# A change to a kernel

A Trainium2 kernel in Tile. Each change is traced through the code before it is run; then its result is given, and at the end why.

## The inputs

From the reference program:

~~~python
D_MODEL = 2048
BATCH = 1
SEQ = 512
DEPTH = 1
DEC_BATCH = 8
DEC_SEQ = 4
PAST_LEN = 1024
PAGE_SIZE = 128
N_BRANCH = 4
BRANCH_W = D_MODEL // N_BRANCH
CHUNK = 128
A_GROUPS = 4
A_GDIM = BRANCH_W // A_GROUPS
CONV_W = 31
H_C = 4
HD = BRANCH_W // H_C
Q_BLOCK = 128
FORGET_BIAS = 3.0
N_MEM = 256
H_M = 4
HD_M = BRANCH_W // H_M
IN_COLS = 12 * BRANCH_W + H_C + N_BRANCH * D_MODEL
ALPHA = (2 * DEPTH) ** 0.25
BETA = (8 * DEPTH) ** -0.25
LN_EPS = 1e-5
kernel_name = 'hybrid_gated_fox_gmlp_conv_step'
_first_inputs = setup_inputs
_narrow_inputs = setup_inputs
~~~

The reference program's inputs, by name, type and shape:

~~~text
x_prompt: float32 [1, 512, 2048]
x_sample: float32 [8, 4, 2048]
mem_prompt: float32 [1, 256, 2048]
cache_k: float32 [1, 80, 128, 4, 128]
cache_v: float32 [1, 80, 128, 4, 128]
cache_logf: float32 [1, 80, 128, 4]
cache_mem_k: float32 [1, 8, 256, 4, 128]
cache_mem_v: float32 [1, 8, 256, 4, 128]
state_conv: float32 [1, 8, 30, 512]
page_table: int32 [8, 8]
w_in: float32 [1, 2048, 14340]
w_mem_k: float32 [1, 2048, 512]
w_mem_v: float32 [1, 2048, 512]
ln_v_g: float32 [1, 512]
ln_v_b: float32 [1, 512]
w_s: float32 [1, 4, 128, 128]
b_s: float32 [1, 4, 128]
w_dw: float32 [1, 31, 512]
b_dw: float32 [1, 512]
ln_c_g: float32 [1, 512]
ln_c_b: float32 [1, 512]
w_pw: float32 [1, 512, 512]
b_pw: float32 [1, 512]
b_f: float32 [1, 4]
w_branch: float32 [1, 4, 512, 2048]
w_out: float32 [1, 2048, 2048]
ln_g: float32 [1, 2048]
ln_b: float32 [1, 2048]
~~~

## The kernel

This version passes the check below. Parts that the changes do not touch are left out, as marked.

~~~python
from contextlib import ExitStack
import concourse.bass as bass
import concourse.tile as tile
from concourse import mybir
from concourse._compat import with_exitstack
F32 = mybir.dt.float32
F32R = mybir.dt.float32r
I32 = mybir.dt.int32
AF = mybir.ActivationFunctionType
ALU = mybir.AluOpType
AX = mybir.AxisListType
D = 2048
BW = 512
KT = D // 128
HALF = 272
# ... lines 16 to 26 left out
class Side:
# ... lines 28 to 31 left out
    def add(self, gen, chain):
        self.q[chain].append(gen)
        return gen
    def vector(self, n):
        for _ in range(n):
            if self.vec and next(self.vec, self) is self:
                self.vec = None
    def later(self, f):
        self.post.append(f)
    def flush(self):
        while self.post:
            self.post.pop(0)()
    def _run(self, c):
        try:
            return next(self.q[c][0])
        except StopIteration:
            self.q[c].pop(0)
    def step(self, n):
        n = list(n)
        for i in range(max(n)):
            for c in range(2):
                if i < n[c] and self.q[c] and self._run(c):
                    n[c] = 0
    def finish(self, *gens):
        for g in gens:
            for c in range(2):
                while g in self.q[c]:
                    self._run(c)
                    self.flush()
class Piece:
    def __init__(self, **kw):
        self.steps = (2, 1)
# ... lines 64 to 69 stand in the diff
    nc = tc.nc
    V, S, G, T, SP = nc.vector, nc.scalar, nc.gpsimd, nc.tensor, nc.sync
    const = ctx.enter_context(tc.tile_pool(name="const", bufs=1))
    big = ctx.enter_context(tc.tile_pool(name="big", bufs=1))
    acc_p = ctx.enter_context(tc.tile_pool(name="acc", bufs=4, space=bass.MemoryType.PSUM))
    dram = ctx.enter_context(tc.tile_pool(name="dram", bufs=1, space=bass.MemoryType.DRAM))
    ps_p = ctx.enter_context(tc.tile_pool(name="ps", bufs=4, space=bass.MemoryType.PSUM))
    cnt = [0]
    def nm(p):
        cnt[0] += 1
        return f"{p}{cnt[0]}"
    def slot(shape, dt=F32, n="slot"):
        return big.tile(shape, dt, tag="slot", bufs=18, name=nm(n))
    def kt_t(shape, dt=F32, n="kt"):
        return big.tile(shape, dt, tag="kt", bufs=3, name=nm(n))
    def s2(shape, dt=F32, n="s2"):
        return big.tile(shape, dt, tag="s2", bufs=5, name=nm(n))
    def st(shape, dt=F32, n="st"):
        return big.tile(shape, dt, tag="st", bufs=8, name=nm(n))
    def ps():
        return ps_p.tile([128, 512], F32, tag="ps", name=nm("ps"))
    def accb():
        return acc_p.tile([128, 512], F32, tag="acc", name=nm("acc"))
# ... lines 93 to 95 left out
    w_branch = I["w_branch"][0]
# ... lines 97 to 105 left out
    side = Side()
# ... lines 107 to 119 left out
    def tri(out, n, sign, op, fill):
        G.affine_select(out=out, in_=out, pattern=[[sign, n]], base=0, channel_multiplier=-sign,
                        compare_op=op, fill=fill)
    def consts_first():
        G.memset(ident, 0.0)
        G.affine_select(out=ident, in_=ident, pattern=[[-1, 128]], base=0, channel_multiplier=1,
                        compare_op=ALU.not_equal, fill=1.0)
    def consts_rest():
        pf = st([128, 1], n="pf")
        G.iota(pf, pattern=[[0, 1]], base=0, channel_multiplier=1, allow_small_or_imprecise_dtypes=True)
        G.dma_start(out=idx, in_=I["page_table"].rearrange("b g -> (b g)").partition_broadcast(128))
        G.memset(eps, EPS)
        V.memset(bf8, 0.0)
        G.dma_start(out=bf8[0:4], in_=I["b_f"].rearrange("o h -> h o"))
        G.memset(blku, 1.0)
        tri(blku, 32, 1, ALU.is_ge, 0.0)
        G.affine_select(out=blku, in_=blku, pattern=[[-4, 8], [0, 4]], base=0, channel_multiplier=1,
                        compare_op=ALU.is_ge, fill=0.0)
        V.tensor_copy(out=expd.rearrange("p (h y) -> p h y", h=4), in_=blku.unsqueeze(1).to_broadcast([32, 4, 32]))
        V.tensor_reduce(out=mhead, in_=ident.rearrange("p (h y) -> p h y", h=4), axis=AX.X, op=ALU.add)
        V.memset(ncr.bitcast(F32), 0.0)
        V.tensor_scalar(out=idx, in0=idx, scalar1=128.0, scalar2=pf, op0=ALU.mult, op1=ALU.add)
# ... lines 142 to 144 left out
    def t_mnew():
        for _ in range(6):
# ... lines 147 to 149 left out
        V.tensor_scalar(out=mnew, in0=b[:, 0:32], scalar1=-1.0, scalar2=-NEG, op0=ALU.add, op1=ALU.mult)
        yield
    def t_cconv():
        w = s2([124, 128], n="wdwr")
        G.dma_start(out=w, in_=I["w_dw"][0].rearrange("j (c p) -> (j c) p", p=128))
        c = s2([16, 128], n="cstr")
        for i, k in enumerate(("b_dw", "ln_c_g", "ln_c_b", "b_pw")):
            G.dma_start(out=c[4 * i:4 * i + 4], in_=I[k].rearrange("o (c p) -> (o c) p", p=128))
        for _ in range(4):
# ... lines 159 to 163 left out
        V.tensor_copy(out=t[:, 0:124], in_=b[:, 0:124])
        V.tensor_copy(out=t[:, 124:140], in_=b[:, 128:144])
# ... lines 166 to 170 left out
    def x_load(kg):
        a = slot([128, 4, 512], n="xr")
        xraw[kg] = a
        if kg:
            SP.dma_start(out=a, in_=xp[:, kg * 512:(kg + 1) * 512].rearrange("(j p) c -> p j c", p=128))
            return
        for p in pieces[0:2]:
            p.raw = big.tile([128, 2, 256], F32, tag="raw", bufs=5, name=nm("raw"))
        for k in range(4):
            SP.dma_start(out=a[:, :, k * 128:(k + 1) * 128],
                         in_=xp[:, k * 128:(k + 1) * 128].rearrange("(j p) c -> p j c", p=128))
            SP.dma_start(out=pieces[k // 2].raw[:, k % 2], in_=w_in[k * 128:(k + 1) * 128, Q_C:Q_C + 256])
    def xs_load(kg):
        xsraw[kg] = kt_t([16, 2, 512], n="xsr")
        SP.dma_start(out=xsraw[kg], in_=xs[:, kg * 512:(kg + 1) * 512].rearrange("(j p) c -> p j c", p=16))
    def split(hi, lo, src):
        S.activation(out=hi, in_=src, func=AF.Copy)
        V.tensor_tensor(out=lo, in0=src, in1=hi.bitcast(F32), op=ALU.subtract)
# ... lines 189 to 191 left out
    def x_make(kg, k):
        a, b = xraw[kg], xsraw[kg]
        if k == 0:
            xhl[kg] = (slot([128, 4, 2, HALF], F32R, n="xh"), slot([128, 4, 2, HALF], F32R, n="xl"))
        h, l = xhl[kg]
        for hf in range(2):
# ... lines 198 to 200 left out
            T.transpose(p[:, 256:272], b[:, hf, k * 128:(k + 1) * 128], ident[0:16, 0:16])
            split(h[:, k, hf, :], l[:, k, hf, :], p[:, 0:HALF])
    pieces = []
    def std_load(p):
        p.raw = big.tile([128, 2, 256], F32, tag="raw", bufs=5, name=nm("raw"))
        SP.dma_start(out=p.raw, in_=p.src.rearrange("(k p) c -> p k c", p=128))
    def std_conv(p):
        p.w = big.tile([128, 2, 2, 256], F32R, tag="whl", bufs=4, name=nm("whl"))
        split_later(p.w[:, 0], p.w[:, 1], p.raw)
    def mm_k(p, mv, c, k):
        if p.first and k == 0:
            p.st[c] = [accb() for _ in p.parts]
        for wp, mp in ((0, 0), (0, 1), (1, 0)):
            for i, (lo, hi) in enumerate(p.parts):
                T.matmul(out=p.st[c][i][:, 0:hi - lo], lhsT=p.w[:, wp, k, c * 128:(c + 1) * 128],
                         rhs=mv[mp][:, p.k0 + k, lo:hi],
                         start=(p.first or (c, i) == p.fresh) and k == 0 and wp == 0 and mp == 0,
                         stop=p.last and k == 1 and wp == 1, skip_group_check=p.fresh is not None)
    def std_mm(p):
        mv = p.mov()
# ... lines 221 to 226 stand in the diff
            for k in range(2):
                mm_k(p, mv, c, k)
            side.flush()
        if p.last:
            p.later = evac_col(p, 0)
    def evac_col(p, c):
        return [p.fn(c, i, p.st[c][i][:, 0:hi - lo]) for i, (lo, hi) in enumerate(p.parts)]
    def std_evac(p):
        for f in p.later + evac_col(p, 1):
            if f:
                f()
    def add_pair(src, movs, fn, done=None, parts=((0, HALF), (HALF, 2 * HALF)), steps=(2, 1), after=None):
        s = {}
        n = 2 * len(movs)
        for g in range(n):
            p = Piece(src=src[g * 256:(g + 1) * 256], mov=movs[g // 2], k0=2 * (g % 2), first=g == 0, last=g == n - 1,
                      st=s, fn=fn, load=std_load, conv=std_conv, mm=std_mm, parts=parts, steps=steps)
            if after and g % 2:
                p.after = after[g // 2]
            if p.last:
                def ev(p=p):
                    std_evac(p)
                    if done:
                        done()
                p.evac = ev
            pieces.append(p)
    sx = {}
    XSEL = {"P1": (0, 0), "P2": (1, 0), "P4": (1, 1)}
    SSEL = {"P5": 0, "P6": 1, "P7": 2, "P3": 3}
    def t_sx(kgs):
        for kg in kgs:
            sx[kg] = (slot([128, 2, 4, HALF], F32R, n="sh"), slot([128, 2, 4, HALF], F32R, n="sl"))
            (h11, h12, h21, h22), (l11, l12, l21, l22) = [
                [t.bitcast(F32).rearrange("p (j k) x t -> p j k x t", k=2)[:, :, k, x] for x in range(2) for k in range(2)]
                for t in xhl[kg]]
            tmp = kt_t([128, 2, 2, HALF], n="sxt")
            t1, t2 = tmp[:, 0], tmp[:, 1]
            for o, a, b, op, i in ((t1, h21, h22, ALU.add, None), (t2, l21, l22, ALU.add, None), (t1, t1, t2, ALU.add, 0),
                                   (t1, t1, h11, ALU.subtract, None), (t1, t1, l11, ALU.subtract, 1),
                                   (t1, h12, t1, ALU.subtract, None), (t1, t1, l12, ALU.add, 3),
                                   (t2, h11, h21, ALU.subtract, None), (t1, l11, l21, ALU.subtract, None),
                                   (t2, t2, t1, ALU.add, 2)):
                side.later(lambda o=o, a=a, b=b, op=op: V.tensor_tensor(out=o, in0=a, in1=b, op=op))
                yield 1
                if i is not None:
                    side.later(lambda o=o, i=i: split(sx[kg][0][:, :, i], sx[kg][1][:, :, i], o))
                    yield 1
    def s_load(p):
        if p.kind == "P1":
            n = 2 * len(p.kgs)
            for k in range(2):
                for c in range(2):
                    t = p.s["B", k, c] = s2([128, n, 128], n="sw")
                    SP.dma_start(out=t, in_=p.src[0:n * 256, c * 128:(c + 1) * 128]
                                 .rearrange("(i k p) c -> k p i c", k=2, p=128)[k])
    def s_conv(p):
        side.flush()
        b = p.s["B", 0, 0], p.s["B", 0, 1], p.s["B", 1, 0], p.s["B", 1, 1]
        src = {"P1": 0, "P5": 0, "P3": 3, "P6": 3, "P7": 1, "P2": 2, "P4": 2}[p.kind]
        p.w = big.tile([128, 2, 2 * len(p.kgs), 128], F32R, tag="whl", bufs=4, name=nm("whl"))
        split_later(p.w[:, 0], p.w[:, 1], b[src])
        def sub(o, x, y):
            side.later(lambda: V.tensor_tensor(out=b[o], in0=b[x], in1=b[y], op=ALU.subtract))
        if p.kind == "P1":
            sub(0, 1, 0)
        elif p.kind == "P5":
            sub(1, 3, 1)
        elif p.kind == "P3":
            sub(3, 3, 0)
        elif p.kind == "P2":
# ... lines 297 to 302 stand in the diff
            p.st[0], p.st[1] = [b_, a], [c_, d]
            s["gs"] = kt_t([128, 2, 2, HALF], n="gs")
        hf, c = {"P2": (0, 0), "P5": (0, 1), "P3": (0, 1)}.get(p.kind, (1, 0))
        acc = p.st[c][hf][:, 0:HALF]
        n = 2 * len(p.kgs)
        for i in range(n):
            kg, j = p.kgs[i // 2], i % 2
            for wp, mp in ((0, 0), (0, 1), (1, 0)):
                if p.kind in XSEL:
                    k, x = XSEL[p.kind]
                    mv = xhl[kg][mp][:, 2 * j + k, x]
                else:
                    mv = sx[kg][mp][:, j, SSEL[p.kind]]
                T.matmul(out=acc, lhsT=p.w[:, wp, i, :], rhs=mv,
                         start=p.kind in ("P1", "P2", "P5") and i == 0 and wp == 0 and mp == 0,
                         stop=i == n - 1 and wp == 1, skip_group_check=True)
        side.flush()
        gs = s["gs"]
        d = {"P1": gs[:, 0, 0, :], "P5": gs[:, 1, 1, :], "P6": gs[:, 1, 0, :]}.get(p.kind)
        if d is not None:
            S.activation(out=d, in_=acc, func=AF.Copy)
        elif p.kind == "P7":
            V.tensor_tensor(out=gs[:, 1, 1, :], in0=gs[:, 1, 1, :], in1=acc, op=ALU.add)
    def add_strassen(src, movs, fn, kgs, after=()):
        st_, s = {}, {}
        kinds = ("P1", "P5", "P6", "P3", "P7", "P2", "P4")
# ... lines 329 to 334 stand in the diff
        for g in rest:
            p = Piece(src=src[g * 256:(g + 1) * 256], mov=movs[g // 2], k0=2 * (g % 2), first=False, last=g == rest[-1],
                      st=st_, fn=lambda c, i, a: fn(c, i, a, s["gs"][:, c, i, :]), load=std_load, conv=std_conv,
                      mm=std_mm, parts=((0, HALF), (HALF, 2 * HALF)), fresh=(1, 1) if g == rest[0] else ())
# ... lines 339 to 345 stand in the diff
    def flat(hl):
        return [t.rearrange("p k x y -> p k (x y)") for t in hl]
    xmov = [lambda kg=kg: flat(xhl[kg]) for kg in range(4)]
    def add_proj(col, fn, done=None, **kw):
        for m in range(2):
            add_pair(w_in[:, col + m * 256:col + (m + 1) * 256], xmov,
                     lambda c, hf, a, m=m: fn(2 * m + c, hf, a), done if m == 1 else None, **kw)
    def tcols(j):
        return j // 2, (j % 2) * 128
    B = {}
    def blk(n):
        B[n] = slot([128, 4, 2, HALF], n=n)
        return B[n]
    def lazy(n):
        return B[n] if n in B else blk(n)
    tasks = {}
    def ev_qc(c, hf, a):
        S.activation(out=lazy("qc")[:, c, hf, :], in_=a, func=AF.Copy, scale=QS)
    def ev_kc(c, hf, a):
        V.tensor_copy(out=lazy("kc")[:, c, hf, :], in_=a)
    def ev_vc(c, hf, a):
        S.activation(out=lazy("vcT")[:, c, hf, :], in_=a, func=AF.Copy)
    def sample(src):
        sm = s2([128, 4, 32], n="sm")
        G.tensor_copy(out=sm.rearrange("p c (x y) -> p c x y", x=2), in_=src[:, :, :, 256:272])
# ... lines 371 to 380 left out
    def t_kout():
        sm = sample(B["kc"])
        for j in range(5):
# ... lines 384 to 388 left out
            SP.dma_start(out=O["ks"] if j == 4 else O["kp"][j * 128:(j + 1) * 128], in_=s[0:n])
            yield
    def t_vtok():
        v = slot([128, 2176], n="vt")
        B["vt"] = v[:, 0:2048].rearrange("p (j c) -> p j c", j=4)
        B["caus"] = v[:, 2048:2176]
        G.memset(B["caus"], 0.0)
        tri(B["caus"], 128, -1, ALU.is_ge, NEG)
        sm = sample(B["vcT"])
        for j in range(5):
# ... lines 399 to 403 left out
            SP.dma_start(out=O["vs"] if j == 4 else O["vp"][j * 128:(j + 1) * 128], in_=d)
            yield
    def f_load(p):
        p.raw = big.tile([128, 16, 4], F32, tag="raw", bufs=5, name=nm("raw"))
        SP.dma_start(out=p.raw, in_=w_in[:, F_C:F_C + 4].rearrange("(k p) c -> p k c", p=128))
# ... lines 409 to 411 left out
    def f_mm(p):
        p.acc = [accb(), accb()]
        for kt in range(KT):
            for mp in range(2):
                for hf in range(2):
                    T.matmul(out=p.acc[hf][0:8, 0:HALF], lhsT=p.w[:, kt, :],
# ... lines 418 to 420 left out
    def f_evac(p):
        zf = kt_t([8, 2, HALF], n="zf")
        for hf in range(2):
            V.tensor_scalar(out=zf[:, hf, :], in0=p.acc[hf][0:8, 0:HALF], scalar1=bf8, scalar2=None, op0=ALU.add)
        tasks["f"] = side.add(t_f(zf), 1)
    def t_f(zf):
        zs = s2([8, 2, 16], n="zs")
        V.tensor_copy(out=zs, in_=zf[:, :, 256:272])
# ... lines 429 to 441 left out
        V.tensor_scalar(out=a, in0=z, scalar1=-1.0, scalar2=None, op0=ALU.mult)
        V.tensor_tensor(out=a, in0=a, in1=z, op=ALU.max)
        S.activation(out=e, in_=a, func=AF.Exp, scale=-1.0)
        V.tensor_scalar(out=u, in0=e, scalar1=1.0, scalar2=None, op0=ALU.add)
        S.activation(out=l, in_=u, func=AF.Ln)
        yield
        V.tensor_scalar(out=m, in0=u, scalar1=1.0, scalar2=None, op0=ALU.is_equal)
        V.tensor_scalar(out=a, in0=u, scalar1=-1.0, scalar2=None, op0=ALU.add)
        V.tensor_tensor(out=a, in0=a, in1=m, op=ALU.add)
        V.reciprocal(out=a, in_=a)
        V.tensor_tensor(out=l, in0=l, in1=a, op=ALU.mult)
        V.tensor_tensor(out=l, in0=l, in1=m, op=ALU.add)
        V.tensor_tensor(out=l, in0=l, in1=e, op=ALU.mult)
        V.tensor_scalar(out=z, in0=z, scalar1=0.0, scalar2=None, op0=ALU.min)
        V.tensor_tensor(out=lf, in0=z, in1=l, op=ALU.subtract)
        SP.dma_start(out=O["lfp"].rearrange("(j p) h -> p j h", p=128), in_=lf[:, 0:4, :])
        SP.dma_start(out=O["lfs"], in_=lf[0:32, 4, :])
        yield
        tt = s2([128, 256], n="tri")
        G.memset(tt, 1.0)
# ... lines 462 to 468 left out
        V.tensor_copy(out=cq.rearrange("p j h -> p (j h)"), in_=b[:, 0:16])
        V.tensor_copy(out=tot.rearrange("p j h -> p (j h)"), in_=b[:, 16:32])
# ... lines 471 to 479 left out
        V.tensor_scalar(out=nt, in0=b[0:4], scalar1=-1.0, scalar2=None, op0=ALU.mult)
        for kh in range(2):
            ni = nt[:, kh * 256:(kh + 1) * 256]
            V.tensor_copy(out=ncr[64 * kh:64 * kh + 4], in_=ni)
            nh = kt_t([4, 256], F32R, n="nh")
# ... lines 485 to 487 left out
    def softmax(P, groups=1):
        nmx = st([128, 2], n="nmx")
        rs = st([128, 2], n="rs")
        V.tensor_reduce(out=nmx[:, 0:groups], in_=P, axis=AX.X, op=ALU.max, negate=True)
        for g in range(groups):
            S.activation(out=P[:, g], in_=P[:, g], func=AF.Exp, bias=nmx[:, g:g + 1], accum_out=rs[:, g:g + 1])
        def scale():
            V.reciprocal(out=rs[:, 0:groups], in_=rs[:, 0:groups])
            for g in range(groups):
                V.tensor_scalar(out=P[:, g], in0=P[:, g], scalar1=rs[:, g:g + 1], scalar2=None, op0=ALU.mult)
        return scale
    def t_attn_c():
        q, k, vt = B["qc"], B["kc"], B["vt"]
# ... lines 501 to 521 left out
        def st_t(h, qt):
            n = (qt + 1) * 128
            P = Ps.pop((h, qt))[0]
# ... lines 525 to 530 left out
        def st_v(h, qt):
            hf, o = tcols(qt)
            PT = PTs.pop((h, qt))
# ... lines 534 to 545 left out
            if 0 <= i - 2 < n:
                st_t(*jobs[i - 2])
                yield
            if i < n:
                st_s(*jobs[i])
                yield
    qscr = {k: dram.tile([32, 512], F32, name="q" + k) for k in ("qc", "qm")}
    S_ = {}
    def t_qtok(k):
        sm = sample(B[k])
        yield
        b = ps()
        tok_major(B[k], 4, b, sm)
        yield
        t = s2([32, 512], n="qt")
        V.tensor_copy(out=t, in_=b[0:32])
        SP.dma_start(out=qscr[k], in_=t)
        if k == "qc":
            side.vec = v_scores()
        yield
# ... lines 566 to 573 stand in the diff
        def load_page(n):
            if n < len(pages):
                k, b, pg, _ = pages[n]
                if k == "qc":
                    gpage(kr[:, n % 2], ck, b, pg)
                else:
                    SP.dma_start(out=kr[:, n % 2], in_=cmk[b, pg * 128:(pg + 1) * 128].rearrange("p h d -> p (h d)"))
        def load_q(i, t):
            if i < len(batches):
                k, b, _ = batches[i]
                r = b * 4 + t
                SP.dma_start(out=qb[:, t], in_=qscr[k][r:r + 1].rearrange("o c -> (o c)").partition_broadcast(128))
        load_page(0)
        for t in range(4):
            load_q(0, t)
        for _ in range(24):
            yield
        for n, (k, b, pg, i) in enumerate(pages):
            if k == "qm" and k not in S_:
                S_[k] = s2([128, 256], n="Lm")
            for t in range(4):
                for h in range(4):
                    o = pg * 128 + h * 32 + b * 4 + t
                    junk = S_["junk"] if "junk" in S_ else S_.setdefault("junk", ct([128, 128], n="junk"))
                    V.tensor_tensor_reduce(out=junk, in0=kr[:, n % 2, h * 128:(h + 1) * 128],
                                           in1=qb[:, t, h * 128:(h + 1) * 128], op0=ALU.mult, op1=ALU.add, scale=1.0,
                                           scalar=0.0, accum_out=S_[k][:, o:o + 1])
# ... lines 601 to 607 left out
            if pg == batches[i][2] - 1:
                done[k] += 1
                if done[k] == 8:
                    tasks["d" + k] = side.add(t_decode(k), 0)
    def t_new():
        while any(tasks["f"] in c for c in side.q):
            yield
        L = S_["qc"]
        prep = kt_t([128, 1088], n="prep")
# ... lines 617 to 619 left out
        V.tensor_tensor(out=t4, in0=b[:, 0:4], in1=mhead, op=ALU.mult)
        V.tensor_reduce(out=cqr, in_=t4, axis=AX.X, op=ALU.add)
        nl = prep[0:32, 0:128]
        V.tensor_scalar(out=nl.rearrange("p (h y) -> p h y", h=4),
                        in0=lf[0:32, 4, :].unsqueeze(2).to_broadcast([32, 4, 32]), scalar1=-1.0, scalar2=None,
                        op0=ALU.mult)
        qn = prep[:, 128:256].rearrange("p (h y) -> p h y", h=4)
        kn = prep[:, 256:384].rearrange("p (h y) -> p h y", h=4)
        for d, sr in ((qn, B["qc"]), (kn, B["kc"])):
# ... lines 629 to 634 left out
        V.scalar_tensor_tensor(out=L[:, NPG * 128:NPG * 128 + 32], in0=b[:, 0:32], scalar=cqr, in1=mnew, op0=ALU.add,
                               op1=ALU.add)
        yield
    def t_bias():
        L = S_["qc"]
        idxl = st([64, 1], I32, n="idxl")
        G.dma_start(out=idxl, in_=I["page_table"].rearrange("b (g o) -> (b g) o", o=1))
        gl = s2([64, 512], n="gl")
        G.indirect_dma_start(out=gl, out_offset=None, in_=clf,
                             in_offset=bass.IndirectOffsetOnAxis(ap=idxl[:, 0:1], axis=0))
        prep = kt_t([128, 1088], n="prep")
        ts = prep[:, 0:256]
        G.memset(ts, 1.0)
        tri(ts[:, 0:128], 128, -1, ALU.is_gt, 0.0)
        for _ in range(3):
# ... lines 650 to 654 left out
        V.tensor_copy(out=lp, in_=b[:, 0:256])
# ... lines 656 to 663 left out
        lv = L[:, 0:NPG * 128].rearrange("p (g y t) -> p g y t", g=NPG, t=4)
        V.tensor_tensor(out=lv, in0=lv,
                        in1=b[:, 0:256].rearrange("p (y g) -> p g y", g=NPG).unsqueeze(3).to_broadcast([128, NPG, 32, 4]),
                        op=ALU.add)
        yield 1
    def t_decode(k):
        q, L = B[k], S_[k]
        fox = k == "qc"
# ... lines 672 to 676 left out
        for kc in range(npg // pc):
            b = ps()
            for pg in range(pc):
                o = (kc * pc + pg) * 128
                T.transpose(b[:, pg * 128:(pg + 1) * 128], L[:, o:o + 128], ident)
            d = L[:, kc * pc * 128:(kc + 1) * pc * 128]
# ... lines 683 to 687 left out
        scale = softmax(L.rearrange("p (g n) -> p g n", g=1))
# ... lines 689 to 693 left out
        def load_v(i):
            if i < len(vo):
                g, pg = vo[i]
                vl[i] = slot([128, 4, 512], n="vr")
# ... lines 698 to 700 left out
                else:
                    SP.dma_start(out=vl[i], in_=cmv[4 * g:4 * g + 4, pg * 128:(pg + 1) * 128]
# ... lines 703 to 705 left out
        PT = (slot if fox else s2)([128, npg, 8, 32], n="PTs")
        G.memset(PT[:, :, :, 16:32], 0.0)
        for kc in range(npg // pc):
            b = ps()
            for pg in range(pc):
                o = (kc * pc + pg) * 128
                T.transpose(b[:, pg * 128:(pg + 1) * 128], L[:, o:o + 128], ident)
# ... lines 713 to 720 left out
        if fox:
            b = ps()
            T.transpose(b[0:32, 0:128], L[:, npg * 128:npg * 128 + 32], ident)
            PnT = s2([64, 8, 32], n="PnT")[32:64]
            G.memset(PnT[:, :, 16:32], 0.0)
# ... lines 726 to 735 left out
        for i, (g, pg) in enumerate(vo):
            if pg == 0:
                ob = ps()
            vr = vl.pop(i)
# ... lines 740 to 752 left out
            for _ in range(2):
# ... lines 754 to 756 left out
    def gpage(dst, src, b, pg):
        j = b * NPG + pg
        G.indirect_dma_start(out=dst, out_offset=None, in_=src,
# ... lines 760 to 763 left out
    def m_load(p):
        p.raw = big.tile([128, 512], F32, tag="raw", bufs=5, name=nm("raw"))
        SP.dma_start(out=p.raw, in_=p.src)
        if p.wi == 0 and p.kt % 2 == 0:
            if p.kt == 0:
                mem["ring"] = slot([128, 4, 2, 256], n="mr")
            t = mem["ring"][:, p.kt // 2 % 4]
            SP.dma_start(out=t, in_=memp[:, p.kt * 128:(p.kt + 2) * 128].rearrange("(j p) c -> p j c", p=128))
            mem["r"] = t
    def m_conv(p):
        p.w = big.tile([128, 2, 512], F32R, tag="whl", bufs=4, name=nm("whl"))
        split_later(p.w[:, 0], p.w[:, 1], p.raw)
        if p.wi == 0 and p.kt % 2 == 0:
            t = mem["ring"][:, p.kt // 2 % 4]
# ... lines 778 to 781 left out
            if p.kt == 0:
                mem["T"] = slot([128, 2, 2, 512], F32R, n="mT")
            m = mem["T"][:, p.kt // 2 % 2]
            split_later(m[:, 0], m[:, 1], b)
    def m_mm(p):
        side.step(p.steps if p.wi == 0 else (0, 0))
# ... lines 788 to 797 left out
    def m_evac(p):
        if p.wi == 0:
            B["mkv"] = slot([128, 2048], n="mkv")
            mem["k"] = [s2([128, 512], n="mk") for _ in range(2)]
            for j in range(2):
                S.activation(out=mem["k"][j], in_=mem["a", 0, j], func=AF.Copy)
                SP.dma_start(out=O["mkp"][j * 128:(j + 1) * 128], in_=mem["k"][j])
        else:
            for j in range(2):
                d = B["mkv"][:, 1024 + j * 512:1024 + (j + 1) * 512]
                V.tensor_copy(out=d, in_=mem["a", 1, j])
                SP.dma_start(out=O["mvp"][j * 128:(j + 1) * 128], in_=d)
# ... lines 810 to 815 left out
            tasks["am"] = side.add(t_attn_m(), 1)
    def t_attn_m():
# ... lines 818 to 828 left out
        def st_t(h, hf):
            P = Ps.pop((h, hf))[0]
# ... lines 831 to 838 left out
        def st_v(h, hf):
            PT = PTs.pop((h, hf))
# ... lines 841 to 853 left out
                st_t(*jobs[i - 2])
                yield
            if i < n:
                st_s(*jobs[i])
                yield
    def ev_gate(n, br, wait=()):
        tmp = {}
        def fn(c, hf, a):
            if br not in B:
                side.finish(*[tasks[t] for t in wait])
                B[br] = (slot([128, 4, 2, HALF], F32R, n="bh"), slot([128, 4, 2, HALF], F32R, n="bl"))
            if c % 2 == 0 and hf == 0:
                tmp[0] = kt_t([128, 2, 2, HALF], n="sg")
            sg = tmp[0][:, c % 2, hf, :]
            S.activation(out=sg, in_=a, func=AF.Sigmoid)
            V.tensor_tensor(out=sg, in0=a, in1=sg, op=ALU.mult)
            def rest():
                V.tensor_tensor(out=sg, in0=sg, in1=B[n][:, c, hf, :], op=ALU.mult)
                split(B[br][0][:, c, hf, :], B[br][1][:, c, hf, :], sg)
# ... lines 873 to 885 stand in the diff
                if not sgs:
                    sgs["gs"] = kt_t([128, 2, 2, HALF], n="gs")
# ... lines 888 to 909 stand in the diff
        S.activation(out=lazy("ua")[:, c, hf, :], in_=a, func=AF.Gelu_apprx_tanh)
    def t_a():
        cA = slot([128, 2176], n="cA")
        wsT = cA[:, 0:512]
        bsb = cA[:, 512:1024].rearrange("p (g t) -> p g t", g=4)
        lng, lnb = cA[:, 1024:1536], cA[:, 1536:2048]
        wsS = cA[0:32, 2048:2176].rearrange("p (g b t) -> p g b t", g=4, b=8)
        SP.dma_start(out=cA[:, 512:1024], in_=I["b_s"].rearrange("o g t -> (o g t)").partition_broadcast(128))
        SP.dma_start(out=lng, in_=I["ln_v_g"][0].partition_broadcast(128))
        SP.dma_start(out=lnb, in_=I["ln_v_b"][0].partition_broadcast(128))
        va = slot([128, 2176], n="vta")
        vt = va[:, 0:2048].rearrange("p (j c) -> p j c", j=4)
        stats = va[:, 2048:2088]
        vs = kt_t([32, 512], n="vsa")
        stt = stats[:, 0:30].rearrange("p (j s) -> p j s", j=5)
        mv = stats[:, 30:40].rearrange("p (j s) -> p j s", j=5)
        V.memset(mv, 1.0)
        rep = va[:, 2088:2120]
        V.tensor_copy(out=rep.rearrange("p (b t) -> p b t", b=8), in_=ident[:, 0:4].unsqueeze(1).to_broadcast([128, 8, 4]))
# ... lines 929 to 938 left out
        SP.dma_start(out=wr, in_=I["w_s"][0].rearrange("g t s -> t g s"))
        G.affine_select(out=wr, in_=wr, pattern=[[0, 4], [-1, 128]], base=0, channel_multiplier=1,
# ... lines 941 to 943 left out
        V.reciprocal(out=rstd, in_=rstd)
        yield
        for j in (4, 0, 1, 2, 3):
            n = 32 if j == 4 else 128
            d = vs if j == 4 else vt[:, j]
            V.scalar_tensor_tensor(out=d, in0=d, scalar=mv[0:n, j, 0:1], in1=lng[0:n], op0=ALU.subtract, op1=ALU.mult)
            V.scalar_tensor_tensor(out=d, in0=d, scalar=rstd[0:n, j:j + 1], in1=lnb[0:n], op0=ALU.mult, op1=ALU.add)
            if j == 4:
                SP.dma_start(out=O["chv"], in_=vs)
# ... lines 953 to 956 left out
        V.tensor_copy(out=wsT, in_=b)
# ... lines 958 to 963 left out
        V.tensor_copy(out=w4, in_=b[0:32, 0:16].rearrange("p (g t) -> p g t", g=4))
        for g in range(4):
            V.tensor_tensor(out=wsS[:, g], in0=w4[:, g].unsqueeze(1).to_broadcast([32, 8, 4]),
                            in1=blku.rearrange("p (b t) -> p b t", b=8), op=ALU.mult)
        yield
        while "ua_done" not in B:
            yield
        u = B["ua"]
        for j in range(4):
# ... lines 973 to 979 left out
            G.tensor_tensor(out=u[:, :, hf, o:o + 128], in0=t, in1=u[:, :, hf, o:o + 128], op=ALU.mult)
# ... lines 981 to 986 left out
        V.tensor_tensor(out=t, in0=b[:, 0:128].rearrange("p (g b t) -> p g b t", g=4, b=8),
                        in1=bsb[:, :, 0:4].unsqueeze(2).to_broadcast([128, 4, 8, 4]), op=ALU.add)
        uv = u[:, :, :, 256:272]
        V.tensor_tensor(out=uv, in0=t.rearrange("p g (x b) t -> p g x (b t)", x=2), in1=uv, op=ALU.mult)
# ... lines 991 to 993 left out
    def ev_bb(c, hf, a):
        if "hb" not in B:
            B["hb"] = slot([128, 4, 542], n="hb")
            V.memset(B["hb"][:, :, 0:30], 0.0)
            B["hs"] = kt_t([128, 4, 8, 34], n="hs")
        sg = s2([128, HALF], n="sb")
        S.activation(out=sg, in_=a, func=AF.Sigmoid)
        ab = B["ab"][:, c, hf, :]
        V.tensor_tensor(out=B["hb"][:, c, 30 + hf * 256:30 + (hf + 1) * 256], in0=ab[:, 0:256], in1=sg[:, 0:256],
                        op=ALU.mult)
        V.tensor_tensor(out=B["hs"][:, c, 4 * hf:4 * hf + 4, 30:34],
                        in0=ab[:, 256:272].rearrange("p (b t) -> p b t", b=4),
                        in1=sg[:, 256:272].rearrange("p (b t) -> p b t", b=4), op=ALU.mult)
    def t_b():
# ... lines 1008 to 1010 left out
        rr = [s2([120, 512], n="scr") for _ in range(2)]
        for g in range(2):
            SP.dma_start(out=rr[g], in_=sc[g * 120:(g + 1) * 120])
# ... lines 1014 to 1029 left out
        SP.dma_start(out=O["cvp"], in_=o)
        yield
        for g in range(2):
# ... lines 1033 to 1039 left out
            SP.dma_start(out=O["cvs"].rearrange("b i c -> (b i) c")[g * 120:(g + 1) * 120], in_=o)
            yield
        y = blk("yb")
        ys = s2([128, 4, 8, 4], n="ys")
        for t in range(4):
            tmp = kt_t([128, 4, 8, 31], n="cvt")
            V.tensor_tensor(out=tmp, in0=hs[:, :, :, t:t + 31],
                            in1=wdw.rearrange("p j c -> p c j").unsqueeze(2).to_broadcast([128, 4, 8, 31]), op=ALU.mult)
            V.tensor_reduce(out=ys[:, :, :, t], in_=tmp, axis=AX.X, op=ALU.add)
            yield
        for c in range(4):
            V.tensor_scalar(out=y[:, c, :, 256:272], in0=ys[:, c].rearrange("p (x b) t -> p x (b t)", x=2),
                            scalar1=cst[:, c:c + 1], scalar2=None, op0=ALU.add)
        yield
        for c in range(4):
            yv = y[:, c, :, 0:256]
            for j in range(31):
                hv = hb[:, c, j:j + 512].rearrange("p (x t) -> p x t", x=2)
                if j == 0:
                    V.tensor_scalar(out=yv, in0=hv, scalar1=wdw[:, 0, c:c + 1], scalar2=cst[:, c:c + 1], op0=ALU.mult,
                                    op1=ALU.add)
# ... lines 1061 to 1069 stand in the diff
            b = ps()
            for c in range(4):
                T.matmul(out=b[32 * c:32 * c + 32, 0:HALF], lhsT=jn[:, 0:32], rhs=src(c), start=True, stop=True)
            t = s2([128, HALF], n="jt")
            S.activation(out=t, in_=b[:, 0:HALF], func=AF.Copy)
            yield
            b = ps()
            T.matmul(out=b[:, 0:HALF], lhsT=jn, rhs=t, start=True, stop=True)
            return b
        rs = []
        for hf in range(2):
            yv = y[:, :, hf, :]
            b = yield from mean(lambda c: y[:, c, hf, :])
            V.tensor_tensor(out=yv, in0=yv, in1=b[:, 0:HALF].unsqueeze(1).to_broadcast([128, 4, HALF]),
                            op=ALU.subtract)
            sq = kt_t([128, 4, HALF], n="sq")
            S.activation(out=sq, in_=yv, func=AF.Square)
            yield
            b = yield from mean(lambda c: sq[:, c, :])
            r = s2([128, HALF], n="rs")
            S.activation(out=r, in_=b[:, 0:HALF], func=AF.Sqrt, bias=eps)
            V.reciprocal(out=r, in_=r)
            rs.append(r)
            yield
        B["yhl"] = (slot([128, 4, 2, HALF], F32R, n="yh"), slot([128, 4, 2, HALF], F32R, n="yl"))
        for hf in range(2):
            yv = y[:, :, hf, :]
            G.tensor_tensor(out=yv, in0=yv, in1=rs[hf].unsqueeze(1).to_broadcast([128, 4, HALF]), op=ALU.mult)
            sg = [None] * 4
            for c in range(5):
                if c < 4:
                    sg[c] = s2([128, HALF], n="ysg")
                    S.activation(out=sg[c], in_=y[:, c, hf, :], func=AF.Sigmoid, scale=cst[:, 4 + c:5 + c],
                                 bias=cst[:, 8 + c:9 + c])
                if c:
                    z = y[:, c - 1, hf, :]
                    V.tensor_scalar(out=z, in0=z, scalar1=cst[:, 3 + c:4 + c], scalar2=cst[:, 7 + c:8 + c], op0=ALU.mult,
                                    op1=ALU.add)
                    V.tensor_tensor(out=z, in0=z, in1=sg[c - 1], op=ALU.mult)
                    split_later(B["yhl"][0][:, c - 1, hf, :], B["yhl"][1][:, c - 1, hf, :], z)
                yield
    def ev_gb(c, hf, a):
        sg = s2([128, HALF], n="sg")
        S.activation(out=sg, in_=a, func=AF.Sigmoid)
        V.tensor_tensor(out=lazy("gb")[:, c, hf, :], in0=a, in1=sg, op=ALU.mult)
    def ev_pw(c, hf, a):
        if "brB" not in B:
            B["brB"] = (slot([128, 4, 2, HALF], F32R, n="bh"), slot([128, 4, 2, HALF], F32R, n="bl"))
        o = s2([128, HALF], n="pw")
        V.scalar_tensor_tensor(out=o, in0=a, scalar=B["cst"][:, 12 + c:13 + c], in1=B["gb"][:, c, hf, :], op0=ALU.add,
                               op1=ALU.mult)
        return lambda: split(B["brB"][0][:, c, hf, :], B["brB"][1][:, c, hf, :], o)
    hhl = [None] * 4
    def h_split(i):
        def go():
            hhl[i] = (slot([128, 4, 544], F32R, n="hh"), slot([128, 4, 544], F32R, n="hl"))
            for lo, n, hf, o in ((0, HALF, 0, 0), (HALF, 16, 1, 256), (288, 256, 1, 0)):
                split(hhl[i][0][:, :, lo:lo + n], hhl[i][1][:, :, lo:lo + n], hacc[i][:, :, hf, o:o + n])
        return go
    hmov = [lambda i=i: hhl[i] for i in range(4)]
    fin = {}
    def fin_x(g, j):
        def go():
            t = fin["x", g, j] = slot([128, D], n="xa")
            if j == 2:
                SP.dma_start(out=t[0:32], in_=xs)
            else:
                SP.dma_start(out=t, in_=xp[(2 * g + j) * 128:(2 * g + j + 1) * 128])
            if "st" not in fin:
                fin["st"] = slot([128, 3, 8, 6], n="fst")
        return go
    def fin_p(k):
        def go():
            fin[k] = slot([128, D], n=k)
            SP.dma_start(out=fin[k], in_=I[k][0].partition_broadcast(128))
        return go
    def ev_out(c, _, a):
        if c == 0:
            fin["y"] = kt_t([128, 2, 288], n="yT")
# ... lines 1149 to 1153 left out
    def t_out(m, y):
        yield 1
        for j in range(3):
# ... lines 1157 to 1161 left out
            V.scalar_tensor_tensor(out=x, in0=x, scalar=ALPHA, in1=b[0:n, 0:256], op0=ALU.mult, op1=ALU.add)
# ... lines 1163 to 1166 left out
    def t_ln(tiles, rest=0):
# ... lines 1168 to 1182 left out
        for g, j in tiles:
            n, mv, r = par[g, j]
            x = fin["x", g, j]
            for q in range(4):
                w = slice(q * 512, (q + 1) * 512)
                xq, lg, lb = x[0:n, w], fin["ln_g"][0:n, w], fin["ln_b"][0:n, w]
                V.scalar_tensor_tensor(out=xq, in0=xq, scalar=mv[0:n, 0:1], in1=lg, op0=ALU.subtract, op1=ALU.mult)
                V.scalar_tensor_tensor(out=xq, in0=xq, scalar=r[0:n], in1=lb, op0=ALU.mult, op1=ALU.add)
                d = O["ys"][:, w] if j == 2 else O["yp"][(2 * g + j) * 128:(2 * g + j + 1) * 128, w]
                (SP if rest or q % 2 == 0 else S).dma_start(out=d, in_=xq)
                for _ in range(rest):
# ... lines 1194 to 1196 left out
    def o_load(p):
        p.raw = big.tile([128, 512], F32, tag="raw", bufs=5, name=nm("raw"))
        SP.dma_start(out=p.raw, in_=w_out[p.kt * 128:(p.kt + 1) * 128, p.nb * 512:(p.nb + 1) * 512])
    def o_conv(p):
        if p.nb < 3 or p.kt < LATE or p.kt >= 12:
            p.w = big.tile([128, 2, 512], F32R, tag="whl", bufs=4, name=nm("whl"))
        else:
            if p.kt % 2 == 0:
                oacc["w"] = slot([128, 2, 2, 512], F32R, n="wo")
# ... lines 1206 to 1214 left out
    def o_evac(nb, j):
        x = fin["x", 1, j][:, nb * 512:(nb + 1) * 512]
        V.scalar_tensor_tensor(out=x, in0=x, scalar=ALPHA, in1=oacc[nb, j], op0=ALU.mult, op1=ALU.add)
        V.bn_stats(out=fin["st"][:, j, nb], in_=x)
    held = []
    def o_mm(p):
# ... lines 1221 to 1224 left out
        else:
            held.append(p)
        side.flush()
    def o_last(p):
# ... lines 1229 to 1236 left out
        for _ in ln:
            pass
        o_evac(3, 1)
        for _ in t_ln(((1, 1),)):
            pass
    def qc_done():
        side.add(t_qtok("qc"), 1)
    def kc_done():
        tasks["ko"] = side.add(t_kout(), 1)
        side.add(t_new(), 1)
    def vc_done():
        tasks["vt"] = side.add(t_vtok(), 1)
        tasks["ac"] = side.add(t_attn_c(), 1)
    def qm_done():
        side.add(t_qtok("qm"), 0)
    add_proj(Q_C, ev_qc, qc_done)
    fp = Piece(load=f_load, conv=f_conv, mm=f_mm, last=True)
    fp.evac = lambda: f_evac(fp)
    pieces.append(fp)
    add_proj(K_C, ev_kc, kc_done)
    add_proj(V_C, ev_vc, vc_done)
    add_proj(Q_M, ev_qm, qm_done)
    for kt in range(KT):
        for wi, w in enumerate(("w_mem_k", "w_mem_v")):
            p = Piece(load=m_load, conv=m_conv, mm=m_mm, wi=wi, kt=kt, last=kt == KT - 1, src=I[w][0][kt * 128:(kt + 1) * 128])
            if kt == KT - 1:
# ... lines 1263 to 1288 stand in the diff
    for nb in range(4):
        for kt in range(KT):
            p = Piece(load=o_load, conv=o_conv, mm=o_mm, nb=nb, kt=kt, last=kt == KT - 1)
            if p.last:
# ... lines 1293 to 1304 stand in the diff
        marks["out"] + 6: fin_x(0, 2),
        marks["out"] + 16: fin_p("ln_g"),
        marks["out"] + 24: fin_p("ln_b"),
        marks["out"] + 44: fin_x(1, 0),
        marks["out"] + 52: fin_x(1, 1),
    }
    with tc.manual_schedule():
        n = len(pieces)
        for i, p in enumerate(pieces):
            p.i = i
        nload, nconv = 0, 0
        def load():
            nonlocal nload
            pieces[nload].load(pieces[nload])
            nload += 1
        def conv():
            nonlocal nconv
            pieces[nconv].conv(pieces[nconv])
            nconv += 1
            while nload < min(nconv + 4, n):
# ... lines 1325 to 1335 left out
        for p in pieces[0:2]:
            p.w = big.tile([128, 2, 2, 256], F32R, tag="whl", bufs=4, name=nm("whl"))
        def first(k):
            p = pieces[k // 2]
            split(p.w[:, 0, k % 2], p.w[:, 1, k % 2], p.raw[:, k % 2])
        x_make(0, 0)
        first(0)
        x_load(3)
        for j, (i, k) in enumerate(seq):
            if j + 1 < len(seq):
                x_make((j + 1) // 4, (j + 1) % 4)
            if j < 3:
                first(j + 1)
            if k == 1:
                conv()
            for c in range(2):
                mm_k(pieces[i], pieces[i].mov(), c, k)
            side.flush()
            if j == 15:
                consts_rest()
            if j == 3:
                xs_load(3)
        pieces[7].later = evac_col(pieces[7], 0)
        tasks["mn"] = side.add(t_mnew(), 1)
        for i in range(8, n):
            p = pieces[i]
            if i and pieces[i - 1].evac:
                pieces[i - 1].evac()
            if i in at:
# ... lines 1365 to 1371 stand in the diff
        side.finish(*side.q[0])
        side.finish(*[g for q in side.q for g in list(q)])
_INS = ["x_prompt", "x_sample", "mem_prompt", "cache_k", "cache_v", "cache_logf", "cache_mem_k", "cache_mem_v",
        "state_conv", "page_table", "w_in", "w_mem_k", "w_mem_v", "ln_v_g", "ln_v_b", "w_s", "b_s", "w_dw", "b_dw",
        "ln_c_g", "ln_c_b", "w_pw", "b_pw", "b_f", "w_branch", "w_out", "ln_g", "ln_b"]
_OUTS = [(1, 512, 2048), (8, 4, 2048),
         (1, 1, 512, 4, 128), (1, 1, 512, 4, 128), (1, 1, 512, 4), (1, 1, 30, 512),
         (1, 1, 256, 4, 128), (1, 1, 256, 4, 128),
         (1, 8, 4, 4, 128), (1, 8, 4, 4, 128), (1, 8, 4, 4), (1, 8, 30, 512), (1, 8, 4, 512)]
def kernel(**inputs):
    import numpy as _np
    import concourse.bacc as _bacc
    import concourse.tile as _tile
    from concourse import mybir as _mybir
    from concourse.bass_utils import run_bass_kernel_spmd as _run
    nc = _bacc.Bacc("TRN2", target_bir_lowering=False, num_devices=1)
    arrays, ins, outs = {}, {}, []
    for name in _INS:
        a = _np.ascontiguousarray(inputs[name])
        arrays[f"in_{name}_dram"] = a
        ins[name] = nc.dram_tensor(f"in_{name}_dram", a.shape, _mybir.dt.from_np(a.dtype), kind="ExternalInput").ap()
    for i, shape in enumerate(_OUTS):
        outs.append(nc.dram_tensor(f"out_{i}_dram", shape, _mybir.dt.float32, kind="ExternalOutput").ap())
# ... lines 1395 to 1413 left out
~~~

## The check

Each version is built for the chip and then run in the instruction-level simulator with its race detector on. The run must end, and the outputs must be finite and agree with the reference within bounds. A version can fail by a data race, a semaphore race, a deadlock, NaN or inf, wrong values, a read of memory that it has not written, or a refusal by the build. The simulator fills memory that was never written with NaN and refuses most reads of bytes that still belong to an earlier tile. Tile gives a tile its slot at its first write; tiles of one tag take their slots in the order in which the code first writes them, while other ready work may be reordered; a deadlock over slots is found when the kernel is built.

## Change 1, to the kernel above

~~~diff
--- before.py
+++ after.py
@@ -64,6 +64,7 @@
         self.after = None
         self.evac = None
         self.fresh = None
+        self.pre = None
         self.__dict__.update(kw)
 @with_exitstack
 def hybrid_step(ctx: ExitStack, tc: tile.TileContext, I, O):
@@ -221,6 +222,8 @@
         n = p.steps
         if marks["dw"] <= p.i < marks["pw"] and pieces[p.i - 1].last:
             n = (n[0], 0)
+        elif marks["dw"] <= p.i < marks["pw"]:
+            n = (n[0], 2)
         side.step(n)
         side.vector(rate(p.i))
         for c in range(2):
@@ -297,6 +300,7 @@
             sub(2, 2, 3)
     def s_mm(p):
         side.step(p.steps)
+        side.vector(1)
         s = p.s
         if p.kind == "P1":
             a, b_, c_, d = [accb() for _ in range(4)]
@@ -329,6 +333,8 @@
         order = ("P1", "P5", "P3", "P6", "P7", "P2", "P4")
         new = [Piece(src=src, kgs=kgs, kind=k, s=s, st=st_, load=s_load, conv=s_conv, mm=s_mm, steps=(1, 1), last=False,
                      whole=len(kgs) == len(movs)) for k in order]
+        for p in new[1::2]:
+            p.steps = (1, 0)
         for p, k in zip(new, kinds):
             p.mm = lambda _, q=[n for n in new if n.kind == k][0]: s_mm(q)
         rest = [g for g in range(2 * len(movs)) if g // 2 not in kgs]
@@ -339,7 +345,7 @@
             if p.last:
                 p.evac = lambda p=p: std_evac(p)
             new.append(p)
-        for p, f in zip(new[6:], after):
+        for p, f in zip(new[6:], after or ()):
             p.after = f
         pieces.extend(new)
         return s
@@ -566,8 +572,9 @@
     def v_scores():
         batches = [("qc", b, NPG) for b in range(3)] + [("qm", b, 2) for b in range(8)] + \
                   [("qc", b, NPG) for b in range(3, 8)]
-        S_["qc"] = kt_t([128, 1056], n="L")
-        kr = kt_t([128, 2, 512], n="kr")
+        lk = slot([128, 2176], n="lk")
+        S_["qc"] = lk[:, 0:1056]
+        kr = lk[:, 1056:2080].rearrange("p (j c) -> p j c", j=2)
         qb = slot([128, 4, 512], n="qb")
         pages = [(k, b, pg, i) for i, (k, b, n) in enumerate(batches) for pg in range(n)]
         done = {"qc": 0, "qm": 0}
@@ -873,13 +880,27 @@
             return rest
         return fn
     hacc = [None] * 4
+    hscr = [dram.tile([128, 2, 2, HALF], F32, name=f"h{m}") for m in range(8)]
+    behind = []
     def ev_str(c, hf, a, gs):
         if (c, hf) != (0, 1):
             V.tensor_tensor(out=gs, in0=gs, in1=a, op=ALU.add)
             a = gs
         S.activation(out=gs, in_=a, func=AF.Sigmoid)
-    def add_gates(i, br, first, afters=None, strassen=()):
-        sgof = {}
+    def add_gates(i, br, place, afters=None, strassen=()):
+        sgof, hof, ring = {}, {}, {}
+        def h_load(m):
+            if place == 1:
+                if m == 0:
+                    ring[0] = slot([128, 2, 2, 2, HALF], n="hr")
+                hof[m] = ring[0][:, m % 2]
+            else:
+                if m % 2 == 0:
+                    hacc[m // 2] = slot([128, 4, 2, HALF], n="h")
+                hof[m] = hacc[m // 2][:, 2 * (m % 2):2 * (m % 2) + 2]
+            SP.dma_start(out=hof[m], in_=hscr[m])
+        def h_store(m):
+            behind.append((3, lambda: SP.dma_start(out=hscr[m], in_=hof[m])))
         for m in range(8):
             sgof[m] = {}
             def ev_sig(c, hf, a, sgs=sgof[m]):
@@ -888,22 +909,23 @@
                 S.activation(out=sgs["gs"][:, c, hf, :], in_=a, func=AF.Sigmoid)
             def ev_prod(c, hf, a, m=m):
                 gs = sgof[m]["gs"]
-                mt = 2 * m + c
-                if hacc[mt // 4] is None:
-                    hacc[mt // 4] = slot([128, 4, 2, HALF], n="h")
-                hd = hacc[mt // 4][:, mt % 4, hf, :]
                 s = gs[:, c, hf, :]
-                if first:
-                    V.tensor_tensor(out=hd, in0=a, in1=s, op=ALU.mult)
+                V.tensor_tensor(out=s, in0=a, in1=s, op=ALU.mult)
+                if place:
+                    hd = hof[m][:, c, hf, :]
+                    G.tensor_tensor(out=hd, in0=hd, in1=s, op=ALU.add)
                 else:
-                    V.tensor_tensor(out=s, in0=a, in1=s, op=ALU.mult)
-                    G.tensor_tensor(out=hd, in0=hd, in1=s, op=ALU.add)
+                    hof[m] = gs
             col = GATE + i * D + m * 256
+            k = len(pieces)
             if m in strassen:
                 sgof[m] = add_strassen(w_in[:, col:col + 256], xmov, ev_str, (0, 1), afters if m == 7 else ())
             else:
                 add_pair(w_in[:, col:col + 256], xmov, ev_sig, after=afters if m == 7 else None)
-            add_pair(w_branch[i, :, m * 256:(m + 1) * 256], [lambda: flat(B[br])], ev_prod)
+            if place:
+                pieces[k].pre = lambda m=m: h_load(m)
+            add_pair(w_branch[i, :, m * 256:(m + 1) * 256], [lambda: flat(B[br])], ev_prod,
+                     (lambda m=m: h_store(m)) if place < 2 else None)
     def ev_va(c, hf, a):
         S.activation(out=lazy("va")[:, c, hf, :], in_=a, func=AF.Gelu_apprx_tanh)
     def ev_ua(c, hf, a):
@@ -1061,9 +1083,10 @@
                 else:
                     V.scalar_tensor_tensor(out=yv, in0=hv, scalar=wdw[:, j, c:c + 1], in1=yv, op0=ALU.mult,
                                            op1=ALU.add)
-                if j % 2:
-                    yield
+                yield
         del B["hb"], B["hs"]
+        while "gb_on" not in B:
+            yield 1
         jn = s2([128, 128], n="jn")
         V.memset(jn, 1.0 / 128)
         def mean(src):
@@ -1263,26 +1286,28 @@
                 p.evac = lambda p=p: m_evac(p)
             pieces.append(p)
     marks = {}
+    STR = {3: range(8), 2: range(1, 7), 1: range(1, 8)}
     add_proj(V_A, ev_va, lambda: tasks.__setitem__("a", side.add(t_a(), 0)))
     add_proj(U_A, ev_ua, lambda: B.__setitem__("ua_done", 1))
     add_proj(G_A, ev_gate("ua", "brA", ("a",)))
     marks["gates"] = len(pieces)
-    add_gates(0, "brA", True)
+    add_gates(0, "brA", 0)
     add_proj(G_M, ev_gate("qm", "brM", ("am", "dqm")))
-    add_gates(3, "brM", False)
+    marks["gm"] = len(pieces)
+    add_gates(3, "brM", 1, strassen=STR[3])
     marks["conv"] = len(pieces)
     add_proj(A_B, ev_ab)
     add_proj(B_B, ev_bb, lambda: tasks.__setitem__("b", side.add(t_b(), 1)))
     marks["dw"] = len(pieces) + 8
     add_proj(G_C, ev_gate("qc", "brC", ("ac", "dqc")))
-    add_gates(2, "brC", False)
+    add_gates(2, "brC", 1, strassen=STR[2])
+    marks["gb"] = len(pieces)
     add_proj(G_B, ev_gb)
     marks["pw"] = len(pieces)
     for m in range(2):
         add_pair(I["w_pw"][0][:, m * 256:(m + 1) * 256], [lambda: flat(B["yhl"])],
                  lambda c, hf, a, m=m: ev_pw(2 * m + c, hf, a))
-    marks["last"] = len(pieces)
-    add_gates(1, "brB", False, [h_split(0), h_split(1), h_split(2)], range(2, 8))
+    add_gates(1, "brB", 2, [h_split(0), h_split(1), h_split(2)], STR[1])
     marks["out"] = len(pieces)
     for m in range(8):
         add_pair(w_out[:, m * 256:(m + 1) * 256], hmov, ev_out, done_out(m), parts=((0, 288),), steps=(1, 1))
@@ -1293,12 +1318,13 @@
                 p.evac = lambda p=p: o_last(p)
             pieces.append(p)
     def rate(i):
-        return 4 if i < marks["gates"] else 5
+        return 4 if marks["gm"] <= i < marks["conv"] and STR[3] else 5
     at = {
         marks["conv"]: lambda: side.add(t_cconv(), 1),
         marks["pw"]: lambda: side.finish(tasks["b"]),
-        marks["last"]: lambda: tasks.__setitem__("sx", [side.add(t_sx((g,)), 1 - g) for g in (0, 1)]),
-        marks["last"] + 20: lambda: side.finish(*tasks["sx"]),
+        marks["gates"] + 55: lambda: tasks.__setitem__("sx", side.add(t_sx((0, 1)), 0)),
+        marks["gm"]: lambda: side.finish(tasks["sx"]),
+        marks["gb"]: lambda: B.__setitem__("gb_on", 1),
         marks["out"] + 1: h_split(3),
         marks["out"] + 3: fin_x(0, 0),
         marks["out"] + 4: fin_x(0, 1),
@@ -1365,7 +1391,15 @@
                 at[i]()
             while nconv <= min(i + 3, n - 1):
                 conv()
+            if p.pre:
+                p.pre()
             p.mm(p)
+            for _ in range(len(behind)):
+                n_, f = behind.pop(0)
+                if n_:
+                    behind.append((n_ - 1, f))
+                else:
+                    f()
             if p.after:
                 p.after()
         pieces[-1].evac()
~~~

### Trace

1. The diff, in order.
 - `Piece.pre`: a hook run before `p.mm`.
 - `std_mm`: chain 1 gets 2 steps between `dw` and `pw`.
 - `s_mm`: one `side.vector(1)`. Odd Strassen pieces take steps (1, 0). `after or ()`.
 - `v_scores`: L and kr leave tag `kt` (3 buffers) for one `slot` tile `lk` (18 buffers).
 - Eight DRAM tiles `hscr`, the list `behind`, and `add_gates` with `place` 0, 1 or 2.
 - `t_b`: a yield per tap, then a loop until `gb_on`.
 - Strassen in branches 3, 2 and 1; `t_sx` moves to `gates + 55`; new rates and a `behind` loop.

2. Shape of `lk`. It is 2176 fp32 = 8704 bytes, the same as `[128, 4, 2, 272]`, so the slot size does not grow. L is 0:1056 and kr is 1056:2080, 1024 columns viewed as (2, 512). `L[:, NPG*128:NPG*128+32]` with NPG = 8 is 1024:1056, inside L and clear of kr. The ranges are disjoint, and both names are written before use as before. Closed.

3. Are the `hscr` tiles eight different buffers, given `bufs=1`? `qscr` is built by the same form with only `name` differing, and both of its tiles are in use together: the batches run qc, qm, then qc again. Sharing one buffer would break the passing version, so they are separate. Shape `[128, 2, 2, 272]` equals gs, the ring half and `hacc[m//2][:, 2*(m%2):...+2]`.

4. Who writes `hscr[m]` before each read? Branch 0 (`place` 0) sets `hof[m] = gs` after V multiplies in place, and `done` appends (3, store). The last branch piece is evacuated before piece i; the counter goes 3, 2, 1, 0 and the store is emitted after piece i+3. For m = 7 of branch 0 that is G_M's fourth piece. The first load is 16 pieces after branch 0 ends, in branch 3. Branch 3's m = 7 store falls in A_B, and branch 2's m = 7 store in G_B; branches 2 and 1 load later. The Trainium skill says two DMAs on one queue are not ordered and need the completion semaphore; these are Tile tiles, for which the semaphores are generated. Closed.

5. Does the ring half get overwritten before its store? `hof[m]` is half m%2. `h_load(m+2)` is at least 22 pieces after the load of m, and the store of m comes 3 pieces into m+1. The lambda reads `hof[m]` of its own call. Ordered by tile access, so closed.

6. Product operands. V reads one PSUM operand `a` and SBUF `s`, and writes `s`. GpSimd then reads hd and s, both SBUF, with no PSUM, which the Trainium skill forbids for it. In branch 1, `hacc[0..3]` are loaded at m = 0, 2, 4, 6, each m loading its half, so all four halves pairs are full before `h_split`. `h_split(0..2)` run after P4 and the next two pieces of m = 7, when m up to 5 are complete. `h_split(3)` is at `out + 1`, after the last evacuation. Correct values.

7. Callbacks. `k = len(pieces)` is taken before the gate pieces, so `pre` sits on P1 or on the first pair piece. Branch 3 has m = 7 in Strassen with `afters=None`, which `after or ()` covers. Branch 2's m = 7 is a pair with `after=None`. `s_mm(q)` begins with P1, which allocates the accumulators and gs, so the order is sound.

8. sx before use: `t_sx((0, 1))` joins chain 0 at `gates + 55`; `finish` at `gm` runs it, flushing each step. P5 of the first Strassen gate follows. The same sx serves branches 2 and 1, since xhl is unchanged until the end.

9. Slots, late gates(0): xh/xl 8, sx 4, brA 2, qm, qc, lk, qb = 18. G_M: brA has had its last matmul, so brM takes its 2 slots. At `gm`: 8 + 4 + brM 2 + qc + lk + qb = 17, qm having been read for the last time by the last G_M evacuation, and the ring makes 18. It fits exactly.

10. Slots later. Around `t_b`: 12 + qc + hb + yb + brC 2 + ring = 18, and qc is freed by the end of G_C, before the ring. Then 12 + brC 2 + ring + yb, with hb leaving. The yh/yl pair comes only after `gb_on`, when branch 2 is finished: 12 + yb + gb + 2 = 16. In pw: 12 + 2 + gb + brB 2 = 17. Branch 1: 12 + 2 + 4 hacc = 18. At m = 7, P4 is the last reader of kg 0 and 1 and P7 of sx, freeing 8 for three `h_split` calls that take 6. Closed.

11. Does `t_decode("qc")` want slots (PTs and vr) while branch 3 already holds 18? It starts when 80 pages are scored. The rate is 4 on standard pieces there and 1 on Strassen ones, about 31 steps per m against 50 before, which delays it towards A_B. The yields of `v_scores` (601 to 607), any vector call in `m_mm` and the number of vr tiles ahead are left out, so the meeting cannot be fixed. This stays the open risk of a slot cycle, which would be outcome D.

12. `tasks["dqc"]` at G_C: 80 pages at about 16 steps is near 1280. Roughly 184 to 216 pieces at 5 precede `gm`, then 248 in branch 3 and 160 in A_B and B_B: 1328 or more. It exists if the mean holds. dqm comes earlier than before. The qm prefetch needs Q_M's qtok near piece 67, and 24 qc pages last to about piece 116.

13. `s2` (5 buffers): Strassen holds 4 `sw` tiles. The long-lived users in `t_b` are ys, early in G_C, and jn with the rs tiles, which now wait for `gb_on`; gb begins after branch 2, and `finish(tasks["b"])` at `pw` comes after `gb_on`, so that loop ends. Branch 1's m = 0 is a pair, keeping `sw` loads away from `t_b`.

14. `kt`: with L and kr gone, 3 are free. gs(m) of branch 0 lives 3 pieces past its branch, and the next gs is about 8 pieces on. During G_C: hs, cvt and sg make 3; hs has its last read in the taps for ys, before Strassen gs appears.

15. Weighing. No race, wrong operand or unwritten read appears. The riskiest new access is the `hscr` load, closed by tile ordering of store and load. What remains is the exact fit of 18 slots against the decode's timing, which would show as D. The slower rate in branch 3 leans the forecast towards a pass.

Verdict before the run: it passes the check (chance of passing: 66 in 100).

### Result

The version passed the check. It also gave the right result on a Trainium2 chip.

## Why change 1 passed

A near version deadlocked:

~~~text
DeadlockException: Deadlock detected!
Tile pw1772_17654 (needed by I-17655, InstTensorScalarPtr from kernel.py::1142) is waiting for a slot of tag 's2' of pool 'big' (bufs=5); all of that tag's slots are held by pw1771_17652, sw1753_17492, sw1754_17494, sw1755_17496, sw1756_17498.
Tile acc1777_17671 (needed by I-17673, InstMatmult from kernel.py::216) is waiting for a slot of tag 'acc' of pool 'acc' (bufs=4); all of that tag's slots are held by acc1765_17594, acc1766_17608, acc1767_17609, acc1776_17670.
If the tiles on a line above must be live at the same time, raise bufs= for their tag or give some of them another tag.
  line 1444, in kernel: with _tile.TileContext(nc) as tc:
~~~

From that version to this one:

~~~diff
--- before.py
+++ after.py
@@ -1287,5 +1287,5 @@
             pieces.append(p)
     marks = {}
-    STR = {3: range(8), 2: range(1, 7), 1: range(8)}
+    STR = {3: range(8), 2: range(1, 7), 1: range(1, 8)}
     add_proj(V_A, ev_va, lambda: tasks.__setitem__("a", side.add(t_a(), 0)))
     add_proj(U_A, ev_ua, lambda: B.__setitem__("ua_done", 1))
~~~

The place that decides between the two versions is tag `s2`, with `bufs=5`, where the `w_pw` pieces meet branch 1. `std_evac` builds its whole list, `p.later + evac_col(p, 1)`, before it runs any returned split. Two `pw` tiles from column 0 and two from column 1 are therefore live together, so an evacuation needs four of the five slots.

A Strassen P1 takes four `sw` tiles in `s_load`. `while nconv <= min(i + 3, n - 1)` and `while nload < min(nconv + 4, n)` let loads reach piece i + 7.

With `range(8)`, P1 stands at pw + 4 and is loaded from i = pw - 3, before the pw evacuations. The message shows exactly this: `pw1772_17654` waits while `pw1771_17652` and four `sw` tiles hold all five slots. Likely `pw1771`'s split comes behind the blocked vector instruction, and the `sw` tiles are freed only by later Strassen pieces. The `acc` line is likely a consequence.

With `1: range(1, 8)`, m = 0 is a pair: 8 gate and 2 branch pieces put P1 at pw + 14, loaded at i = pw + 7. The last pw evacuation is at i = pw + 4. The deciding rule, that all slots of a tag may be held by tiles whose release comes later, is in the message; the counts come from the code.

The trace in hindsight. Step 13 comes nearest, but only partly. It has `s2` at 5, four `sw` tiles and "Branch 1's m = 0 is a pair", yet it names `t_b` as what the pair protects. The message names the `pw` tiles of `ev_pw`, whose four live tiles were never counted. 

Step 11's doubt about decode slots rested on left-out lines, and step 12's 16 steps per page was an estimate. The pass settles that no slot cycle arises there in this version and that `dqc` exists when needed. Its 31 steps recount as 7 + 6 × 4.

To carry over. When prefetched pieces of a new kind share a tag with deferred evacuations, count that tag's live tiles at the boundary, using the load reach in pieces and every tile allocated before the first deferred release runs.
